# Two transformer layers: bidirectional RWKV state scan, latent attention and feed-forward

A Trainium2 kernel in Tile, and a series of changes to it. Each change is traced through the code, then its result is given.

The kernel runs two layers over 1,152 tokens, 1,024 latent and 128 context, with projections split into high and low F32R parts. In `rwkv`, nine segments pass through `rw_operands` generators (the flows), then `rw_scan` and `rw_post`, while each `slot` also advances the attention generator `mla`. A flow builds its operands, inverts small triangular blocks in `rw_solve` through `Xb` and DRAM, and completes `xz` in `rw_double` with `Q`; the scan of segment i reads that `xz`. Inside `manual_schedule` each engine follows the traced order, so the distribution of turns over i and k fixes how the pieces interleave. Tile adds the waits between accesses of one tile, and a tag's next tile waits until its slot is released.

## The inputs

The reference program's inputs, by name, type and shape:

~~~text
x_prompt: float32 [1, 128, 1024]
x_sample: float32 [1, 1024, 1024]
cache_ckv: float32 [1, 2, 128, 128]
cache_krope: float32 [1, 2, 128, 32]
state_rwkv: float32 [1, 2, 2, 4, 64, 64]
c: float32 [1, 1024]
c_ctx: float32 [1024]
ada_w: float32 [2, 1024, 6144]
ada_b: float32 [2, 6144]
w_in: float32 [2, 1024, 2080]
rw_conv: float32 [2, 3, 1152]
rw_w0: float32 [2, 2, 256]
rw_w2: float32 [2, 2, 64, 256]
rw_a0: float32 [2, 2, 256]
rw_a2: float32 [2, 2, 64, 256]
rw_g2: float32 [2, 128, 256]
rw_kk: float32 [2, 256]
rw_ka: float32 [2, 256]
rw_rk: float32 [2, 4, 64]
rw_gn_g: float32 [2, 256]
rw_gn_b: float32 [2, 256]
mla_q_norm: float32 [2, 256]
mla_q_up: float32 [2, 256, 768]
mla_kv_norm: float32 [2, 128]
mla_kv_up: float32 [2, 128, 1024]
gm_norm_g: float32 [2, 256]
gm_norm_b: float32 [2, 256]
gm_ws: float32 [2, 4, 128, 128]
gm_bs: float32 [2, 4, 128]
w_out: float32 [2, 1024, 1024]
ln1_g: float32 [2, 1024]
ln1_b: float32 [2, 1024]
ffn_w_in: float32 [2, 1024, 5632]
ffn_w_out: float32 [2, 2816, 1024]
ln2_g: float32 [2, 1024]
ln2_b: float32 [2, 1024]
~~~

## The kernel

This version passes the check below. Parts that the changes do not touch are left out, as marked.

~~~python
import math
from contextlib import ExitStack
import numpy as np
import concourse.bass as bass
import concourse.tile as tile
from concourse import mybir
F32 = mybir.dt.float32
F32R = mybir.dt.float32r
AF = mybir.ActivationFunctionType
ALU = mybir.AluOpType
AX = mybir.AxisListType
PSUM = bass.MemoryType.PSUM
DRAM = bass.MemoryType.DRAM
D = 1024
KD = D // 128
DEPTH = 2
T_LAT, T_CTX = 1024, 128
T = T_LAT + T_CTX
NT = T // 128
BLK = 384
NB = T // BLK
RW_IN = 1152
N_IN = 2080
D_FF = 2816
NF = D_FF // 128
ALPHA = (2 * DEPTH) ** 0.25
LAM = math.exp(-0.5)
MLA_SCALE = 96 ** -0.5
C = 64
VECS = [("ln1_g", 8), ("ln1_b", 8), ("ln2_g", 8), ("ln2_b", 8), ("rw_conv", 27), ("rw_w0", 4), ("rw_a0", 4),
        ("rw_kk", 2), ("rw_ka", 2), ("rw_rk", 2), ("rw_gn_g", 2), ("rw_gn_b", 2), ("mla_q_norm", 2), ("mla_kv_norm", 1)]
VOFF = {}
# ... lines 33 to 36 left out
NVEC = _o
COFF = {"ident": 0, "mask": 128, "q1": 256, "q2": 320, "bones": 384, "sel2": 512}
NCONST = 514
ZR, ZK, ZKK, ZV, ZG = (0, 3), (1, 4), (2, 5), (6, 7), 8
NK = T + 128
NQR = 128
def host_constants():
# ... lines 44 to 54 left out
    out[98, 512:514] = 1.0
    tok = np.arange(T_LAT)
    inv = (np.float32(10000.0) ** (-np.arange(8, dtype=np.float32) / np.float32(8))).astype(np.float32)
    rr, cc = (tok // 64).astype(np.float32), (tok % 64).astype(np.float32)
    ang = np.concatenate([rr[:, None] * inv, cc[:, None] * inv], -1).astype(np.float32)
    cos, sin = np.cos(ang).astype(np.float32), np.sin(ang).astype(np.float32)
    cos = np.concatenate([cos, np.ones((T_CTX, 16), np.float32)], 0)
    sin = np.concatenate([sin, np.zeros((T_CTX, 16), np.float32)], 0)
    rq = np.stack([np.tile(cos.T, (8, 1)), np.tile(sin.T, (8, 1))], 1)
    rk = np.concatenate([cos, sin], 1).reshape(NT, 128, 32).transpose(1, 0, 2)
    return {"k_consts": out, "k_ropeq": np.ascontiguousarray(rq), "k_ropek": np.ascontiguousarray(rk)}
class Net:
    def __init__(self, ctx, tc, I, O, depth=DEPTH, dbg=None):
        self.ctx, self.tc, self.nc, self.I, self.O, self.depth, self.dbg = ctx, tc, tc.nc, I, O, depth, dbg
        self.uid = 0
        self.order = (0, 1, 2)
        self.flip = 0
    def pool(self, name, side=None, space=None, bufs=1):
# ... lines 73 to 78 left out
        p = st.enter_context(self.tc.tile_pool(**kw))
        return p, st.close
    def t(self, pool, shape, tag, dt=F32, bufs=None):
        self.uid += 1
        kw = dict(tag=tag, name=f"{tag}_{self.uid}")
        if bufs:
            kw["bufs"] = bufs
        return pool.tile(shape, dt, **kw)
    def psum(self, stream="ps"):
        b = self.banks[stream]
        b.append(b.pop(0))
        return self.t(self.ps, [128, 512], f"b{b[-1]}")
    def streams(self, **banks):
        self.banks = {k: [int(b) for b in x] for k, x in banks.items()}
    def mm3(self, out, terms):
        n = len(terms)
        mm = self.nc.tensor.matmul
        for i, (ah, al, bh, bl) in enumerate(terms):
            mm(out, ah, bh, start=(i == 0), stop=False)
            mm(out, ah, bl, start=False, stop=False)
            mm(out, al, bh, start=False, stop=(i == n - 1))
    def split(self, hi, lo, src, lo_eng=None):
        self.nc.scalar.copy(hi, src)
        (lo_eng or self.nc.vector).tensor_tensor(lo, src, hi.bitcast(F32), op=ALU.subtract)
    def copy(self, out, in_):
        self.flip ^= 1
        if self.flip:
            self.nc.scalar.copy(out, in_)
        else:
            self.nc.vector.tensor_copy(out, in_)
    def rsqrt(self, out, in_, n):
        self.nc.gpsimd.tensor_tensor(out, in_, self.mhalf[:, 0:n], op=ALU.pow)
    def dump(self, name, ap):
        if self.dbg is not None and name in self.O:
            self.nc.sync.dma_start(self.O[name], ap)
    def setup(self):
        nc = self.nc
        self.const, c0 = self.pool("const")
        self.ps, c1 = self.pool("ps", space=PSUM)
        self.streams(ps="0123", bg="67", mp="45")
        self.dram, c2 = self.pool("dram", space=DRAM)
        for c in (c0, c1, c2):
            self.ctx.callback(c)
        cst = self.t(self.const, [128, NCONST], "cst")
        nc.sync.dma_start(cst, self.I["k_consts"])
        c = lambda n, w: cst[:, COFF[n]:COFF[n] + w]
        self.ident, self.mask, self.q1, self.q2, self.bones = c("ident", 128), c("mask", 128), c("q1", 64), c("q2", 64), c("bones", 128)
# ... lines 126 to 129 left out
        d = lambda shape, tag, dt=F32: self.t(self.dram, shape, tag, dt)
        self.yd = d([128, 8, T], "yd")
        self.zA = d([NT, 128, 416], "zA")
        self.zd = d([128, 9, T], "zd")
        self.sd = d([128, 2, 4, T], "sd")
        self.vtd = d([2, 2, 64, T // C, 2, 64], "vtd")
        self.vd = d([10, 128, 512], "vd")
        self.qd = d([8, 112, 2, T], "qd")
# ... lines 138 to 174 left out
    def v(self, l, name, i=0, n=1):
        o = VOFF[name] + i
        return self.vec[l][:, o:o + n]
# ... lines 178 to 213 left out
    def gate(self, l, which, c, pool):
        out = self.t(pool, [128, D], "gate")
        self.nc.gpsimd.dma_start(out, self.gd[l][which, c:c + 1].to_broadcast([128, D]))
        return out
    def mod_cols(self, l, shift):
        return self.modT[l][:, 8 * shift + 8:8 * shift + 16, :], self.modT[l][:, 8 * shift:8 * shift + 8, :]
    def mod_norm(self, l, shift, ln, lg, pool):
        s, t = self.mod_cols(l, shift)
        g, b = (self.v(lg, f"{ln}_{x}", 0, 8).rearrange("p (k o) -> p k o", o=1).to_broadcast([128, 8, 2]) for x in "gb")
        o = self.t(pool, [128, 2, 8, 2], "mn" + ln)
        self.nc.vector.tensor_tensor(o[:, 0], s, g, op=ALU.mult)
        self.nc.vector.tensor_tensor(o[:, 1], s, b, op=ALU.mult)
        self.nc.vector.tensor_tensor(o[:, 1], o[:, 1], t, op=ALU.add)
        return o[:, 0], o[:, 1]
    def hy(self):
        return self.t(self.hyp, [128, KD, BLK], "hyh", F32R, bufs=3), self.t(self.hyp, [128, KD, BLK], "hyl", F32R, bufs=3)
# ... lines 230 to 247 left out
    def raw(self, size, ring=None):
        pool, n, tag = ring or (self.w, 1, "wr")
        return self.t(pool, [128, 2 * T if tag == "fx" else 2048], tag, bufs=n)[:, 0:size]
    def load(self, src, a, b, ring=None):
        r = self.raw(a * b, ring)
        v = r.rearrange("p (a b) -> p a b", a=a)
        for dst, s in src if isinstance(src, list) else [(slice(0, b), src)]:
            self.nc.sync.dma_start(v[:, :, dst], s)
        return r
    def split_w(self, r, a, tiles=None, eng=None, parts=1):
        size = r.shape[-1]
        hi, lo = (x[:, 0:size] for x in tiles or [self.t(self.w, [128, 2048], "w", F32R) for _ in range(2)])
        self.nc.scalar.copy(hi, r)
        for i in range(parts):
            s = slice(size * i // parts, size * (i + 1) // parts)
            (eng or self.nc.gpsimd).tensor_tensor(lo[:, s], r[:, s], hi[:, s].bitcast(F32), op=ALU.subtract)
        return tuple(x.rearrange("p (a b) -> p a b", a=a) for x in (hi, lo))
    def load_split(self, src, a, b):
        return self.split_w(self.load(src, a, b), a, eng=self.nc.vector if a == KD else None)
    def w_in_chunk(self, l, c0, n):
        return self.load_split(self.I["w_in"][l, :, c0:c0 + n].rearrange("(k p) n -> p k n", p=128), KD, n)
    def tok(self, l, c0, n, fn):
        wh, wl = self.w_in_chunk(l, c0, n)
        for i in range(NT):
            p = self.psum()
            hh, hl = self.h[i // 3]
            s = slice(128 * (i % 3), 128 * (i % 3) + 128)
            self.mm3(p[:, 0:n], [(hh[:, k, s], hl[:, k, s], wh[:, k, :], wl[:, k, :]) for k in range(KD)])
            fn(i, p[:, 0:n])
    def project_a(self, l, tmp, ada=None, rows=None):
        nc = self.nc
        w = []
        def half(e):
            src = self.I["w_in"][l, 512 * e:512 * e + 512, RW_IN:RW_IN + 416].rearrange("(k p) n -> p k n", p=128)
            w.append(self.split_w(self.load(src, 4, 416), 4, eng=nc.vector))
        def part(b, ps, e):
            hh, hl = self.h[b]
            wh, wl = w[e]
            for j, p in enumerate(ps):
                s = slice(128 * j, 128 * j + 128)
                for k in range(4):
                    for n, (x, y) in enumerate(((hh, wh), (hh, wl), (hl, wh))):
                        nc.tensor.matmul(p, x[:, 4 * e + k, s], y[:, k], start=(e + k + n == 0), stop=(e == 1 and k == 3 and n == 2))
# ... lines 291 to 298 left out
        for g in groups:
            ps = {b: [self.psum("mp" if b == 1 and j and rows else "ps")[:, 0:416] for j in range(3)] for b in g}
            for e in range(2):
                if rows and g[0] == 0:
                    rows(g, e)
                for b in g:
                    part(b, ps[b], e)
                    if rows and b == e == 0:
                        ada(1, 3)
                        half(1)
# ... lines 309 to 317 left out
    def project_cols(self, l, tmp, tmp2):
# ... lines 319 to 330 left out
        def decay(m, zc):
            for d in range(2):
                for ct in range(2):
# ... lines 334 to 337 left out
                        o = x[:, b * BLK:b * BLK + BLK] if d == 0 else x[:, T - b * BLK - BLK:T - b * BLK][:, ::-1]
                        i = 4 * (m - 6) + 2 * d + ct
                        nc.scalar.activation(o, p[:, 0:BLK], AF.Tanh, scale=0.5, bias=hv[:, i:i + 1])
                    if m == 6:
                        nc.vector.tensor_scalar(x, x, 0.5, 0.5, op0=ALU.mult, op1=ALU.add)
                        y = self.t(tmp, [128, T], "kk", bufs=2)
                        for b in range(NB):
                            bs = slice(b * BLK, b * BLK + BLK)
                            nc.vector.tensor_tensor_scan(y[:, bs], smask, x[:, bs], 0.0, op0=ALU.mult, op1=ALU.add)
                        x = y
                    else:
                        nc.gpsimd.tensor_scalar(x, x, -0.5, -0.5, op0=ALU.mult, op1=ALU.add)
                    nc.scalar.dma_start(self.sd[:, d, 2 * (m - 6) + ct], x)
        def values(ct, zc):
            for d in range(2):
                x = zc
                if d == 1:
                    x = self.t(tmp, [128, T], "kk", bufs=2)
                    nc.gpsimd.tensor_copy(x, zc[:, ::-1])
                o = self.t(tmp, [128, NT, 128], "kk", bufs=2)
                for i0 in range(0, NT, 3):
                    p = self.psum("bg")
                    for i in range(3):
                        nc.tensor.transpose(p[:, 128 * i:128 * i + 128], x[:, 128 * (i0 + i):128 * (i0 + i) + 128], self.ident)
                    self.copy(o[:, i0:i0 + 3].rearrange("p a b -> p (a b)"), p[:, 0:BLK])
                for half in range(2):
                    for h in range(2):
                        nc.scalar.dma_start(self.vtd[d, h, :, half::2, ct], o[64 * half:64 * half + 64, :, 64 * h:64 * h + 64])
        for mp in (2, 3, 1, 0, 4):
            n = 256 if mp < 4 else 128
            wh, wl = self.w_in_chunk(l, 256 * mp, n)
            for mi in range(n // 128):
                m = 2 * mp + mi
                z = self.t(tmp, [128, T + 3], "zraw", bufs=2)
                nc.gpsimd.memset(z[:, 0:1], 0.0)
                nc.gpsimd.memset(z[:, T_LAT + 1:T_LAT + 2], 0.0)
                nc.gpsimd.memset(z[:, T + 2:T + 3], 0.0)
                sl = slice(128 * mi, 128 * mi + 128)
                for b in range(NB):
# ... lines 377 to 381 left out
                    else:
                        nc.scalar.copy(z[:, 1 + b * BLK:1 + T_LAT], p[:, 0:256])
                        nc.scalar.copy(z[:, 2 + T_LAT:2 + T], p[:, 256:BLK])
                zc = self.t(tmp, [128, T], "zc", bufs=2)
                w = [self.v(l, "rw_conv", 9 * i + m) for i in range(3)]
                for o, n_, d in ((0, T_LAT, 0), (T_LAT + 1, T_CTX, T_LAT)):
                    out = zc[:, d:d + n_]
                    nc.scalar.activation(out, z[:, o + 1:o + 1 + n_], AF.Copy, scale=w[1])
# ... lines 390 to 453 left out
        def take(ring):
            ring.append(ring.pop(0))
            return ring[-1]
# ... lines 457 to 603 left out
            def up(w, x0, x1):
                p = self.psum("mp")
                self.mm3(p[:, 0:BLK], [(w[0][:, k][x0].rearrange(x1), w[1][:, k][x0].rearrange(x1), zqh[:, k, bs], zql[:, k, bs]) for k in range(2)])
                return p
# ... lines 608 to 627 left out
    def mla(self, l, ap):
        nc = self.nc
        def load(h, q0, kT):
            lat = q0 < T_LAT
            nq = 512 if lat else 128
            nt = nq // 128
            x_ = "" if lat else "c"
            t = q_tiles[x_].pop(0)
            q_tiles[x_].append(t)
            nc.scalar.dma_start(t[0:112].bitcast(F32), self.qd[h, :, :, q0:q0 + nq])
            qT = t[:, 0], t[:, 1]
            mx = self.t(ap, [128, 4, 3], "mx" + x_, bufs=3)
            m = 128 if lat else 132
            def score(p, i, k0, n):
                nc.tensor.matmul(p[:, 0:n], qT[0][:, 128 * i:128 * i + 128], kT[0][:, k0:k0 + n], start=True, stop=True)
            def wide(i, c):
                p = self.psum("as")
                score(p, i, 512 * c, 512)
                nc.vector.tensor_reduce(mx[:, i, c:c + 1], p, axis=AX.X, op=ALU.max)
            def narrow():
                p = self.psum("as")
                for i in range(nt):
                    score(p[:, 128 * i:], i, T if lat else T_LAT, 128)
                nc.vector.tensor_reduce(mx[:, 0:nt, 2] if lat else eye[:, m:m + 1], p[:, 0:nq].rearrange("p (i k) -> p i k", i=nt), axis=AX.X, op=ALU.max)
                if lat:
                    nc.vector.tensor_reduce(eye[:, m:m + nt], mx[:, 0:nt], axis=AX.X, op=ALU.max)
            def last():
                p = self.psum("as")
                for i in range(nt):
                    nc.tensor.matmul(p[0:97, 128 * i:128 * i + 128], eye[:, m + i - 96:m + i + 1], eye[:, 0:128], start=True, stop=True)
                nc.scalar.mul(qT[0][96:97, 0:nq], p[96:97, 0:nq], -1.0)
            steps = [lambda i=i, c=c: wide(i, c) for i in range(nt) for c in range(2)] if lat else []
            return qT, [*steps, narrow, last]
        def scores(kT, qT, kt_, nq, P):
            ks = slice(128 * kt_, 128 * kt_ + 128)
            p = self.psum("as")
            self.mm3(p[:, 0:nq], [(kT[0][:, ks], kT[1][:, ks], qT[0], qT[1])])
            nc.scalar.activation(P[:, 0:nq], p[:, 0:nq], AF.Exp, scale=MLA_SCALE)
        def finish(h, q0, nq, po, acc):
            w = min(nq, 256)
            parts = range(nq // w)
            r = slice(0, 64 * len(parts))
            o = self.t(ap, [128, 256], "o", bufs=2)
            nc.scalar.copy(o[r, 0:w], po[r, 0:w])
            yield
            p = self.psum("as")
            for i in parts:
                nc.tensor.matmul(p[64 * i:64 * i + 64, 0:w], ones, acc[:, w * i:w * i + w], start=True, stop=True)
            rc = self.t(ap, [128, 256], "rc")
            nc.vector.reciprocal(rc[r, 0:w], p[r, 0:w])
            nc.gpsimd.tensor_tensor(o[r, 0:w], rc[r, 0:w], o[r, 0:w], op=ALU.mult)
            yield
            c = slice(64 * (h % 2), 64 * (h % 2) + 64)
            for i in parts:
                nc.scalar.dma_start(self.yd[c, 2 + h // 2, q0 + w * i:q0 + w * i + w], o[64 * i:64 * i + 64, 0:w])
        def head(h):
            kT = k_tiles[h % 2]
            nc.scalar.dma_start(kT[0:64].bitcast(F32), self.kd[h])
            return kT[:, 0], kT[:, 1]
        def values(h):
            vts[h] = self.t(ap, [128, 10, 64], "vt", bufs=2)
            nc.scalar.dma_start(vts[h], self.vd[:, :, 64 * h:64 * h + 64].rearrange("g p n -> p g n"))
        eye = self.t(ap, [128, 133], "eye", F32R)
        nc.vector.tensor_copy(eye[:, 0:128], self.ident)
        ones = self.t(ap, [128, 64], "ones")
        nc.vector.memset(ones, 1.0)
        q_tiles = {x: [self.t(ap, [NQR, 2, nq], f"qT{x}{i}", F32R) for i in range(n)] for x, nq, n in (("", 512, 3), ("c", 128, 2))}
        k_tiles = [self.t(ap, [NQR, 2, NK], f"kT{i}", F32R) for i in range(2)]
        for n, t in enumerate([k_tiles[0], q_tiles[""][0], q_tiles[""][1], q_tiles["c"][0], k_tiles[1], q_tiles[""][2], q_tiles["c"][1]]):
            (nc.gpsimd if n % 2 else nc.vector).memset(t[96:128].bitcast(F32), 0.0)
        for t in k_tiles:
            nc.vector.memset(t[96:97, 0].bitcast(F32), 1.0)
            nc.sync.dma_start(t[64:96].bitcast(F32), self.krd)
        units = [(h, q) for h in range(8) for q in ([0], [T_LAT, 512])]
        heads, vts, blocks, late = {}, {}, [], []
        self.written = 0
        def prepare(n):
            if n >= len(units):
                return []
            h, qs = units[n]
            if h not in heads:
                heads[h] = head(h)
            blocks.append([(q0, *load(h, q0, heads[h])) for q0 in qs])
            *w, narrow, last = blocks[n][-1][2]
            steps = [w[0:2], w[2:4], w[4:6], [w[6], w[7], narrow], [last]]
            for g, f in enumerate(blocks[n][0][2] if len(qs) > 1 else []):
                steps[g + 1].append(f)
            return steps
        for x in prepare(0):
# ... lines 717 to 719 left out
        values(0)
        yield
        before = None
        for n, (h, _) in enumerate(units):
# ... lines 724 to 726 left out
            kT, vt = heads[h], vts[h]
            q0, qT, _ = blocks[n][-1]
            acc = self.t(ap, [128, 512], "acc", bufs=2)
            po, Ps = [], {}
            for g, kts in enumerate(([0, 1], [2, 3], [4, 5], [6, 7], [9])):
                if g == 1 and n % 2 == 0 and h < 7:
                    values(h + 1)
                todo = steps[g] if g < len(steps) else []
                for k in kts:
                    P = Ps[k] = self.t(ap, [128, 512], "P", bufs=4)
# ... lines 737 to 741 left out
                    todo = todo[1:]
                ctx = blocks[n][0] if g == 4 and len(blocks[n]) > 1 else None
                if ctx:
                    accc = self.t(ap, [128, 128], "accc", bufs=2)
                    scores(kT, ctx[1], 8, 128, accc)
                for f in todo:
                    f()
                yield
                if before:
                    before()
                def products(h=h, q0=q0, vt=vt, acc=acc, po=po, Ps=Ps, kts=kts, ctx=ctx):
                    if not po:
                        po.append(self.psum("po"))
                    for k in kts:
                        for i in range(2):
                            nc.tensor.matmul(po[0][64 * i:64 * i + 64, 0:256], vt[:, k], Ps[k][:, 256 * i:256 * i + 256], start=(k == 0), stop=(k == 9))
                    if kts[-1] == 9:
                        late.append(finish(h, q0, 512, po[0], acc))
                        next(late[-1])
                    if ctx:
                        pc = self.psum("as")
                        nc.tensor.matmul(pc[0:64, 0:128], vt[:, 8], accc[:, 0:128], start=True, stop=True)
                        late.append(finish(h, ctx[0], 128, pc, accc))
                        next(late[-1])
                before = products
                for f in late[:g]:
                    next(f, None)
                if g == 3:
                    self.written = n
                    late.clear()
                yield
            carry = steps[5:7]
        before()
        for f in late:
            for _ in range(2):
                next(f, None)
    def rwkv(self, l, rp, other):
        nc = self.nc
        g2 = self.t(rp, [128, 256], "rg2")
        nc.gpsimd.dma_start(g2, self.I["rw_g2"][l])
        hv = self.t(rp, [128, 4], "rhv")
        nc.vector.tensor_scalar(hv[:, 0:2], self.v(l, "rw_ka", 0, 2), -1.0, None, op0=ALU.mult)
        nc.vector.tensor_scalar(hv[:, 2:4], self.v(l, "rw_ka", 0, 2), -1.0, 1.0, op0=ALU.mult, op1=ALU.add)
        brk = self.t(rp, [128, 2, 128], "brk")
        for ct in range(2):
            nc.vector.tensor_scalar(brk[:, ct], self.bones, self.v(l, "rw_rk", ct), None, op0=ALU.mult)
        Q = self.t(rp, [128, 8, 64], "Q")
        nc.gpsimd.memset(Q, 0.0)
        Xb = self.t(rp, [64, 2, 256], "Xb")
        nc.gpsimd.memset(Xb[:, 0], 0.0)
        nc.gpsimd.memset(Xb[:, 0, 0:256:17], 1.0)
# ... lines 793 to 802 left out
        Y = self.t(rp, [128, NT, 2, 128], "Y")
        segs = [(T_LAT, 0, True)] + [(128 * i, T_CTX + 128 * i, False) for i in range(8)]
        n = len(segs)
        kept = [{} for _ in segs]
        flow = [self.rw_operands(segs[i], rp, hv, Q, Xb, self.xbd[i % 4], kept[i]) for i in range(n)]
        def turn(g):
            return lambda: next(g, None)
        def slot(first, work):
            next(other, None)
            for f in first:
                f()
            next(other, None)
            for f in work:
                f()
        def end_of_context():
            p = self.psum("rc")
            for d in range(2):
                for ct in range(2):
                    nc.tensor.transpose(p[0:64, 128 * (2 * d + ct):128 * (2 * d + ct) + 128], state[True][:, ct, d, :], self.ident)
            so = self.t(rp, [64, 512], "so")
            nc.vector.tensor_copy(so, p[0:64])
            nc.sync.dma_start(self.O["o_state"][0, l].rearrange("d h v k -> v (d h) k"), so.rearrange("p (a k) -> p a k", k=64))
        for _ in range(6):
            next(flow[0])
        next(other)
        E = mybir.EngineType
        with self.tc.manual_schedule(engines={E.PE, E.DVE, E.Activation, E.Pool, E.SP}):
            post, posts = [], []
            for i in range(-2, n):
                scan = self.rw_scan(segs[i], rp, Y, state, **kept[i]) if i >= 0 else iter(())
                ends = [turn(p) for p in posts]
                posts = [self.rw_post(l, b, rp, Y, g2, brk) for b in post]
                post = []
                for k in range(6):
                    first, work = [turn(p) for p in posts], [turn(scan)]
                    if 0 <= i + 2 < n:
                        work.append(turn(flow[i + 2]))
                    if 0 <= i + 3 < n:
                        (first if k == 2 else work).append(turn(flow[i + 3]))
                    if 0 <= i + 1 < n and k != 1:
                        (first if k > 1 else work).append(turn(flow[i + 1]))
                    if (i, k) == (1, 2):
                        first.insert(0, end_of_context)
                    slot(first, work + (ends if k == 0 else []))
                if i == 0:
                    post.append(8)
                if i >= 5:
                    post += [8 - i, i - 1]
            ends = [turn(p) for p in posts]
            posts = [self.rw_post(l, b, rp, Y, g2, brk) for b in post]
            for k in range(7):
                slot([], [turn(p) for p in posts] + (ends if k == 0 else []))
    def rw_operands(self, seg, rp, hv, Q, Xb, xd, kept):
        nc = self.nc
        t0, f0, is_ctx = seg
        n = 128
        rows = (slice(0, 64), slice(64, 128))
        ch = lambda a: a.rearrange("p c (j t) -> p c j t", t=C)
        cc = lambda a: a.rearrange("p (j c) t -> p c j t", j=2)
        UV = self.t(rp, [128, 2, 2, 4, 64], "UV", bufs=4)
        zs, vs, stores = [], [], []
        for d in range(2):
            lo = t0 if d == 0 else T - f0 - n
            tn, fn = slice(lo, lo + n), slice(t0, t0 + n) if d == 0 else slice(f0, f0 + n)
            sz = self.t(rp, [128, 4, 128], "szin", bufs=2)
            nc.sync.dma_start(sz, self.sd[:, d, :, fn])
            z = self.t(rp, [128, 6, 128], "zin", bufs=2)
            nc.sync.dma_start(z, self.zd[:, 0:6, tn])
            zs.append((tn, z, sz))
            vs.append(fn.start // C)
        yield
        for d in range(2):
            for h in range(2):
                nc.sync.dma_start(UV[rows[h], h, d], self.vtd[d, h, :, vs[d]:vs[d] + 2].rearrange("p j c v -> p (j c) v"))
        yield
        AR, BK = {}, {}
        EP = self.t(rp, [128, 2, 4], "EP", bufs=4)
        M1 = self.t(rp, [128, 2, 4, 2, 128], "M1", bufs=3)
        BT = self.t(rp, [128, 2, 4, 2, 64], "BT", bufs=3)
        ops = []
        for d, (tn, z, sz) in enumerate(zs):
            rev = (lambda a: a) if d == 0 else (lambda a: a[..., ::-1])
            r, k, kk = (rev(z[:, i:i + 4:3]) for i in range(3))
            cu, ta = sz[:, 0:2], sz[:, 2:4]
            pb = self.t(rp, [128, 4, C + 1], f"PB{d}")
            nc.gpsimd.memset(pb[:, :, 0:1], 1.0)
# ... lines 889 to 894 left out
            nc.gpsimd.tensor_tensor(ta, ta, kk, op=ALU.mult)
            ops.append((r, k, kk, ta, pb, ip, kd))
        yield
        for d, (r, k, kk, ta, pb, ip, kd) in enumerate(ops):
            ar = self.t(rp, [128, 4, 128], f"AR{d}", bufs=4)
# ... lines 900 to 906 left out
            nc.vector.tensor_tensor(cc(bk[:, :, 64:128]), ch(ta), ch(ip), op=ALU.mult)
            yield
        for d, (r, k, kk, ta, pb, ip, kd) in enumerate(ops):
            nc.gpsimd.tensor_tensor(cc(BK[d][64:128, :, 128:192]), ch(kd[64:128]), ch(ip[64:128]), op=ALU.mult)
        for d, (r, k, kk, ta, pb, ip, kd) in enumerate(ops):
            rk = self.t(rp, [128, 2, 128], "pr_r", bufs=2)
            nc.gpsimd.tensor_tensor((lambda a: a if d == 0 else a[..., ::-1])(rk), kd, r, op=ALU.mult)
            stores.append((self.rkd[:, 2 * d:2 * d + 2, zs[d][0]], rk))
        kept.update(AR=AR, EP=EP, UV=UV, M1=M1, BT=BT)
        yield
        bks = (slice(0, 128), slice(64, 192))
        for j in range(2):
# ... lines 919 to 923 left out
            for h in range(2):
                m = M1[:, h, 2 * j:2 * j + 2].rearrange("p c u t -> p (c u) t")
                nc.scalar.copy(m, ps[h])
                nc.gpsimd.tensor_tensor(m, m, self.mask.rearrange("p (o t) -> p o t", o=1).to_broadcast([128, 4, 128]), op=ALU.mult)
            yield
        ps = [self.psum("ra") for _ in range(2)]
        for cj in range(4):
# ... lines 931 to 936 left out
        for a, b in stores:
            nc.sync.dma_start(a, b)
        yield from self.rw_solve(rp, M1, Xb, xd, kept)
        yield from self.rw_double(rp, M1, kept["xz"], Q)
    def rw_solve(self, rp, M1, Xb, xd, kept):
        nc = self.nc
# ... lines 943 to 946 left out
        for g in range(2):
            nc.sync.dma_start(full(ltd[g]), M1[rows[g], 1 - g, :, :, 0:64].rearrange("p c u t -> p (c u) t"))
        yield
        Db = self.t(rp, [64, 16, 16], "Db", bufs=2)
        nc.sync.dma_start(Db, diag(ltd))
        yield
        X, D = Xb[:, 0], Db.rearrange("p a b -> p (a b)")
        def at(a, o, *dims):
            return bass.AP(a.tensor, a.offset + o, [a.ap[0], *([x, y] for x, y in dims)])
        nc.vector.tensor_copy(at(X, 16, (34, 8)), at(D, 1, (34, 8)))
        for s in (2, 4, 8):
            b = 8 // s
            q = self.t(rp, [64, 64], "Xq")
            for x in range(2):
                pr = self.t(rp, [64, 512], "pr_x")
                if x == 0:
                    l, m = (D, s, 34 * s, 1, 0, 16), (X, 0, 34 * s, 0, 1, 16)
                    o = q[:, 0:s * s * b]
                else:
                    l, m = (X, 17 * s, 34 * s, 16, 0, 1), (q, 0, s * s, 0, 1, s)
                    o = at(X, 16 * s, (34 * s, b), (16, s), (1, s))
                def part(a, o, sb, si, sj, sk):
                    if s == 2:
                        return [at(a, o + j * sj, (sb, b), (si, s), (sk, s)) for j in range(s)]
                    return [at(a, o + i * sb, (si, s), (sj, s), (sk, s)) for i in range(b)]
                for p_, l_, m_ in zip(part(pr, 0, s ** 3, s * s, s, 1), part(*l), part(*m)):
                    nc.vector.tensor_tensor(p_, l_, m_, op=ALU.mult)
                nc.vector.tensor_reduce(o, pr[:, 0:s ** 3 * b].rearrange("p (a k) -> p a k", k=s), axis=AX.X, op=ALU.add)
            if s == 4:
                yield
        Xs, Xt = (Xb[:, x].rearrange("p (a b) -> p a b", a=16) for x in range(2))
        nc.vector.tensor_copy(Xt, Xs.rearrange("p a b -> p b a"))
        for x, y in enumerate((Xs, Xt)):
            nc.sync.dma_start(diag(xd[x]), y)
        yield
        xz = kept["xz"] = self.t(rp, [128, 2, 8, 64], "xz", bufs=3)
        for x in range(2):
            for g in range(2):
                nc.sync.dma_start(xz[rows[g], x], full(xd[x, g]))
        yield
    def rw_double(self, rp, M1, xz, Q):
        nc = self.nc
        rows = (slice(0, 64), slice(64, 128))
        L = lambda j, rg, g, c: M1[rg, 1 - g, j // 2, j % 2, c]
        half = lambda a, h: a.rearrange("p j (b h t) -> p j b h t", b=2, h=2)[:, :, :, h]
        jg = [(j, g) for j in range(8) for g in range(2)]
        def bank():
            return self.psum("ra")[:, 0:256].rearrange("p (j b t) -> p j b t", b=2, t=16)
# ... lines 995 to 998 left out
        nc.vector.tensor_tensor(half(Q, 0), p, m.to_broadcast([128, 8, 2, 16]), op=ALU.mult)
        yield
        p = self.psum("ra").rearrange("p (x j b t) -> p x j b t", x=2, b=2, t=16)
        for j, g in jg:
            nc.tensor.matmul(p[rows[g], 0, j], xz[rows[g], 1, j], half(Q[rows[g]], 0)[:, j], start=True, stop=True)
            nc.tensor.matmul(p[rows[g], 1, j], Q[rows[g], j], half(xz[rows[g], 1], 1)[:, j], start=True, stop=True)
        for x in range(2):
            nc.vector.tensor_tensor(half(xz[:, x], x), half(xz[:, x], x), p[:, x], op=ALU.add)
        yield
        A, B = ([slice(64 * g + o, 64 * g + o + 32) for g in range(2)] for o in (0, 32))
        q = self.psum("ra")[:, 0:256].rearrange("p (j t) -> p j t", t=32)
# ... lines 1010 to 1012 left out
        for g in range(2):
            nc.scalar.copy(Q2[B[g]], q[B[g]])
        yield
        q = self.psum("ra")[:, 0:256].rearrange("p (j t) -> p j t", t=32)
        for j, g in jg:
# ... lines 1018 to 1020 left out
    def rw_scan(self, seg, rp, Y, state, AR, EP, UV, M1, BT, xz):
        nc = self.nc
        t0, f0, is_ctx = seg
        X2 = xz[:, 1].rearrange("p (c u) t -> p c u t", u=2)
        rows = (slice(0, 64), slice(64, 128))
        oth = (slice(64, 128), slice(0, 64))
        gu = [(g, ct, u, rows[g]) for ct in range(2) for u in range(2) for g in range(2)]
        p4 = lambda p: p[:, 0:256].rearrange("p (c u t) -> p c u t", c=2, u=2)
        for j in range(2):
            S = state[is_ctx]
            p = p4(self.psum("rc"))
            for g, ct, u, rg in gu:
                h, ro, cj = 1 - g, oth[g], 2 * j + ct
                nc.tensor.matmul(p[rg, ct, u], M1[ro, h, cj, u, 0:64], UV[ro, h, u, cj, :], start=True, stop=(S is None))
                if S is not None:
                    nc.tensor.matmul(p[rg, ct, u], AR[u][ro, cj, 0:64], S[ro, ct, u, :], start=False, stop=True)
            R = self.t(rp, [128, 2, 2, 64], "R", bufs=2)
            nc.scalar.copy(R, p)
            yield
            p = p4(self.psum("rc"))
            for g, ct, u, rg in gu:
                nc.tensor.matmul(p[rg, ct, u], X2[rg, 2 * j + ct, u, :], R[rg, ct, u, :], start=True, stop=True)
            js = slice(2 * j, 2 * j + 2)
            nc.scalar.copy(UV[0:64, 1, :, js].rearrange("p u c v -> p c u v"), p[0:64])
            nc.scalar.copy(UV[64:128, 0, :, js].rearrange("p u c v -> p c u v"), p[64:128])
            yield
            p = self.psum("rc")
            ps_, po = (p[:, a:a + 256].rearrange("p (c u t) -> p c u t", c=2, u=2) for a in (0, 256))
            for h, ct, u, rg in gu:
                nc.tensor.matmul(ps_[rg, ct, u], BT[:, h, 2 * j + ct, u, :], UV[:, h, u, 2 * j + ct, :], start=True, stop=True, skip_group_check=True)
            for n, (h, ct, u, rg) in enumerate(gu):
                nc.tensor.matmul(po[rg, ct, u], UV[:, h, u, 2 * j + ct, :], M1[:, h, 2 * j + ct, u, 64:128], start=(n < 2 or S is None), stop=(S is None), skip_group_check=True)
            if S is not None:
                for h, ct, u, rg in gu:
                    nc.tensor.matmul(po[rg, ct, u], S[rg, ct, u, :], AR[u][rg, 2 * j + ct, 64:128], start=False, stop=True, skip_group_check=True)
            Sn = self.t(rp, [128, 2, 2, 64], "S", bufs=3)
            pc = EP[:, :, 2 * j:2 * j + 2].rearrange("p u (c o) -> p c u o", o=1).to_broadcast([128, 2, 2, 64])
            if S is not None:
                tmp = self.t(rp, [128, 2, 2, 64], "St")
                nc.vector.tensor_tensor(tmp, ps_, S, op=ALU.add)
                nc.vector.tensor_tensor(Sn, tmp, pc, op=ALU.mult)
            else:
                nc.vector.tensor_tensor(Sn, ps_, pc, op=ALU.mult)
            state[is_ctx] = Sn
            tf = t0 + C * j
            tb = T - f0 - C * j - C
            yf, yb = (Y[:, a // 128, :, a % 128:a % 128 + C] for a in (tf, tb))
            if (tf < 512) if not is_ctx else (j == 0):
                nc.scalar.copy(yf, po[:, :, 0])
                nc.scalar.copy(yb, po[:, :, 1, ::-1])
            else:
                nc.vector.tensor_tensor(yf, yf, po[:, :, 0], op=ALU.add)
                nc.vector.tensor_tensor(yb, yb, po[:, :, 1, ::-1], op=ALU.add)
            if j == 0:
                yield
    def rw_post(self, l, b, rp, Y, g2, brk):
        nc = self.nc
        y = Y[:, b]
        s = slice(128 * b, 128 * b + 128)
        rk = self.t(rp, [128, 4, 128], "po_rk", bufs=2)
        vg = self.t(rp, [128, 3, 128], "po_v", bufs=2)
        nc.sync.dma_start(rk, self.rkd[:, :, s])
        nc.sync.dma_start(vg, self.zd[:, 6:9, s])
        yield
        def bank():
            return self.psum("ra")[:, 0:256].rearrange("p (c t) -> p c t", c=2)
        def tmp(tag):
            return self.t(rp, [128, 2, 128], tag, bufs=2)
        p = bank()
        nc.tensor.matmul(p, self.bones, y, start=True, stop=True)
        yc = tmp("po_y")
        nc.vector.scalar_tensor_tensor(yc, p, -1.0 / 64, y, op0=ALU.mult, op1=ALU.add)
        sq = tmp("po_t")
        nc.scalar.activation(sq, yc, AF.Square)
        yield
        p = self.psum("ra")
        for ct in range(2):
            nc.tensor.matmul(p[:, 2 * ct:2 * ct + 2], sq[:, ct], self.bones[:, 0:128:64], start=True, stop=True)
        q = self.t(rp, [128, 4], "po_q", bufs=2)
        nc.vector.tensor_scalar(q, p[:, 0:4], 1.0 / 64, 64e-5, op0=ALU.mult, op1=ALU.add)
        self.rsqrt(q, q, 4)
        wide = tmp("po_t")
        nc.gpsimd.tensor_copy(wide.rearrange("p c (h o) -> p (c h) o", o=64), q.rearrange("p (c o) -> p c o", o=1).to_broadcast([128, 4, 64]))
        yield
        p = bank()
        for ct in range(2):
            nc.tensor.matmul(p[:, ct], wide[:, ct], self.ident, start=True, stop=True)
        nc.vector.tensor_tensor(yc, yc, p, op=ALU.mult)
        for ct in range(2):
            nc.vector.tensor_scalar(yc[:, ct], yc[:, ct], self.v(l, "rw_gn_g", ct), self.v(l, "rw_gn_b", ct), op0=ALU.mult, op1=ALU.add)
        yield
        p = bank()
        for ct in range(2):
# ... lines 1114 to 1116 left out
        nc.vector.tensor_tensor(q, p, vg[:, 0:2], op=ALU.mult)
        nc.gpsimd.tensor_tensor(yc, yc, q, op=ALU.add)
        yield
        p = bank()
        for ct in range(2):
            nc.tensor.matmul(p[:, ct], g2[:, 128 * ct:128 * ct + 128], vg[:, 2], start=True, stop=True)
        nc.vector.tensor_tensor(yc, yc, p, op=ALU.mult)
        yield
        nc.sync.dma_start(self.yd[:, 0:2, s], yc)
    def ln_rows(self, l, name, pool, factor=None, tag="lngb", bufs=None):
        nc = self.nc
        gb = self.t(pool, [128, 2, D], tag, bufs=bufs)
        for x, n in enumerate("gb"):
            nc.gpsimd.dma_start(gb[:, x], self.I[f"{name}_{n}"][l:l + 1].to_broadcast([128, D]))
        if factor is not None:
            nc.gpsimd.tensor_scalar(gb, gb, factor, None, op0=ALU.mult)
        return gb
# ... lines 1134 to 1202 left out
    def x_tile(self, i):
        return self.I["x_sample"][0, 128 * i:128 * i + 128] if i < 8 else self.I["x_prompt"][0]
    def ffn_chunk(self, l, f):
        w = self.I["ffn_w_in"][l]
        src = [(slice(128 * g, 128 * g + 128), w[:, g * D_FF + 128 * f:g * D_FF + 128 * f + 128].rearrange("(k p) n -> p k n", p=128)) for g in range(2)]
        return self.load(src, KD, 256)
    def ffn(self, l, lnp, extra, first):
        nc = self.nc
        accp, close_acc = self.pool("acc", "right")
# ... lines 1212 to 1215 left out
        def chunk_in(f):
            if f < NF - 1:
                h = [self.t(fp, [128, T], x, F32R, bufs=3) for x in ("hidh", "hidl")]
            else:
                x = self.t(lnp, [128, 2 * T], "fx", F32R)
                h = [x[:, 0:T], x[:, T:2 * T]]
            hid[f] = (*h, self.split_w(self.ffn_chunk(l, f), KD) if f else first())
        def chunk_out(f):
            return self.load_split(w_out[128 * f:128 * f + 256].rearrange("(k p) n -> p k n", p=128), 2, D)
# ... lines 1225 to 1316 left out
    def open_span(self):
        self.hyp, c0 = self.pool("hy", "left")
        self.w, c1 = self.pool("w", "left", bufs=4)
        self.adp, c2 = self.pool("ada", "left")
        self.span = [c2, c1, c0]
    def run(self):
# ... lines 1323 to 1331 left out
        def first_ada(*ns):
            for n in ns:
                self.ada(0, n, ap, ring=ring, rows=4)
# ... lines 1335 to 1342 left out
        for l in range(self.depth):
# ... lines 1344 to 1370 left out
            E = mybir.EngineType
# ... lines 1372 to 1380 left out
            def ring():
                self.flop ^= 1
                return (rp, 1, "wr") if self.flop else None
            def load_w(n):
                raw[n] = self.load(self.I["w_out"][l, :, 256 * n:256 * n + 256].rearrange("(k p) n -> p k n", p=128), KD, 256, ring())
                if n < 3:
                    ws[n] = self.split_w(raw[n], KD, [self.t(wp, [128, 2048], f"wo{x}", F32R) for x in range(2)] if n == 2 else None, nc.vector)
# ... lines 1388 to 1416 left out
            f = [self.t(lnp, [128, 2 * T], "fx", F32R)]
            def first():
                return self.split_w(r, KD, [*f, self.t(self.w, [128, 2048], "w", F32R)], nc.vector, 4)
            self.w_out(l, lnp, y, ws, gate, cols, wp)
# ... lines 1421 to 1426 left out
            def extra(i):
                if i == 0 and nl < self.depth:
                    self.load_vecs(nl, self.adp)
                for a in todo[:2 if len(todo) > 10 - i else 1]:
                    self.ada(*a, self.adp, ring=(lnp, 1, "fx"))
                    todo.pop(0)
# ... lines 1433 to 1436 left out
def build(tc, I, O, depth=DEPTH, dbg=None):
    with ExitStack() as ctx:
        Net(ctx, tc, I, O, depth, dbg).run()
_INS = ['x_prompt', 'x_sample', 'cache_ckv', 'cache_krope', 'state_rwkv', 'c', 'c_ctx', 'ada_w', 'ada_b', 'w_in', 'rw_conv',
# ... lines 1441 to 1443 left out
_OUTS = {"o_prompt": (1, T_CTX, D), "o_sample": (1, T_LAT, D), "o_ckv": (1, DEPTH, T_CTX, 128), "o_krope": (1, DEPTH, T_CTX, 32),
         "o_state": (1, DEPTH, 2, 4, 64, 64)}
def kernel(**inputs):
# ... lines 1447 to 1454 left out
    for name, a in arrays.items():
        I[name[3:-5]] = nc.dram_tensor(name, a.shape, mybir.dt.from_np(a.dtype), kind="ExternalInput").ap()
    for name, shape in _OUTS.items():
        O[name] = nc.dram_tensor(f"{name}_dram", shape, F32, kind="ExternalOutput").ap()
# ... lines 1459 to 1463 left out
~~~

## The check

Each version is built for the chip and then run in the instruction-level simulator with its race detector on. The run must end, and the outputs must be finite and agree with the reference within bounds. A version can fail by a data race (a PSUM bank conflict among them), a semaphore race, a deadlock, NaN or inf, wrong values, a read of memory that it has not written, or a refusal by the build. The simulator fills memory that was never written with NaN and refuses most reads of bytes that still belong to an earlier tile. Tile gives a tile its slot at its first write; tiles of one tag take their slots in the order in which the code first writes them, while other ready work may be reordered; a deadlock over slots is found when the kernel is built.

## Change 1, to the kernel above

~~~diff
--- before.py
+++ after.py
@@ -679,7 +679,7 @@
             yield
             c = slice(64 * (h % 2), 64 * (h % 2) + 64)
             for i in parts:
-                nc.scalar.dma_start(self.yd[c, 2 + h // 2, q0 + w * i:q0 + w * i + w], o[64 * i:64 * i + 64, 0:w])
+                nc.gpsimd.dma_start(self.yd[c, 2 + h // 2, q0 + w * i:q0 + w * i + w], o[64 * i:64 * i + 64, 0:w])
         def head(h):
             kT = k_tiles[h % 2]
             nc.scalar.dma_start(kT[0:64].bitcast(F32), self.kd[h])
@@ -694,9 +694,9 @@
         q_tiles = {x: [self.t(ap, [NQR, 2, nq], f"qT{x}{i}", F32R) for i in range(n)] for x, nq, n in (("", 512, 3), ("c", 128, 2))}
         k_tiles = [self.t(ap, [NQR, 2, NK], f"kT{i}", F32R) for i in range(2)]
         for n, t in enumerate([k_tiles[0], q_tiles[""][0], q_tiles[""][1], q_tiles["c"][0], k_tiles[1], q_tiles[""][2], q_tiles["c"][1]]):
-            (nc.gpsimd if n % 2 else nc.vector).memset(t[96:128].bitcast(F32), 0.0)
+            nc.gpsimd.memset(t[96:128].bitcast(F32), 0.0)
         for t in k_tiles:
-            nc.vector.memset(t[96:97, 0].bitcast(F32), 1.0)
+            nc.gpsimd.memset(t[96:97, 0].bitcast(F32), 1.0)
             nc.sync.dma_start(t[64:96].bitcast(F32), self.krd)
         units = [(h, q) for h in range(8) for q in ([0], [T_LAT, 512])]
         heads, vts, blocks, late = {}, {}, [], []
~~~

The change moves the stores of `finish` into `self.yd` from the Activation queue to the Pool queue and puts all start-up memsets of `q_tiles` and `k_tiles` on Pool. Two things are to be checked: whether each store reads `o` after the Pool multiply and before that slot's next `nc.scalar.copy`, and whether row 96 of each `k_tiles` tile ends at 1.0 over the zero fill.

In `finish`, `nc.scalar.copy(o[r, 0:w], po[r, 0:w])` writes `o`, the Pool multiply rewrites it one step later, and the store reads it one step after that. Multiply and store touch the same tile, so Tile makes the store wait for the multiply's completion. A unit makes one finisher, or two with a context block, copied at g = 0 of the next unit, or after the loop for the last unit. `for f in late[:g]:` brings the first to its store at g = 2 and the second at g = 3. The following copies come at g = 0 of the unit after. Two `o` slots therefore suffice, and each reuse waits for a store already traced.

The zero fills of `k_tiles` are entries 0 and 4 of the list, and the fills with 1.0 follow that loop. `t[96:97, 0]` lies inside `t[96:128]`, so Tile orders the two writes. The Trainium skill's "GPSIMD Engine Reference" gives partitions 96 to 111 to one core, so the same core writes row 96 both times. The later loads touch rows 0 to 95 only, and row 96 of half 0 stays at 1.0.

Verdict: it passes the check.

Result: the version passed the check.

## Change 2, to the kernel above

~~~diff
--- before.py
+++ after.py
@@ -106,6 +106,9 @@
             self.nc.scalar.copy(out, in_)
         else:
             self.nc.vector.tensor_copy(out, in_)
+    def both(self, a, b):
+        assert [list(x) for x in a.ap] == [list(x) for x in b.ap]
+        return bass.AP(a.tensor, a.offset, [a.ap[0], [b.offset - a.offset, 2], *a.ap[1:]])
     def rsqrt(self, out, in_, n):
         self.nc.gpsimd.tensor_tensor(out, in_, self.mhalf[:, 0:n], op=ALU.pow)
     def dump(self, name, ap):
@@ -347,7 +350,8 @@
                         x = y
                     else:
                         nc.gpsimd.tensor_scalar(x, x, -0.5, -0.5, op0=ALU.mult, op1=ALU.add)
-                    nc.scalar.dma_start(self.sd[:, d, 2 * (m - 6) + ct], x)
+                    for a, e, o in [(0, T, 0)] if d == 0 else [(0, T_CTX, T_LAT), (T_CTX, T, 0)]:
+                        nc.scalar.dma_start(self.sd[:, d, 2 * (m - 6) + ct, o:o + e - a], x[:, a:e])
         def values(ct, zc):
             for d in range(2):
                 x = zc
@@ -777,6 +781,7 @@
                 next(f, None)
     def rwkv(self, l, rp, other):
         nc = self.nc
+        next(other)
         g2 = self.t(rp, [128, 256], "rg2")
         nc.gpsimd.dma_start(g2, self.I["rw_g2"][l])
         hv = self.t(rp, [128, 4], "rhv")
@@ -824,10 +829,11 @@
             nc.sync.dma_start(self.O["o_state"][0, l].rearrange("d h v k -> v (d h) k"), so.rearrange("p (a k) -> p a k", k=64))
         for _ in range(6):
             next(flow[0])
-        next(other)
         E = mybir.EngineType
         with self.tc.manual_schedule(engines={E.PE, E.DVE, E.Activation, E.Pool, E.SP}):
             post, posts = [], []
+            for _ in range(2):
+                slot([], [])
             for i in range(-2, n):
                 scan = self.rw_scan(segs[i], rp, Y, state, **kept[i]) if i >= 0 else iter(())
                 ends = [turn(p) for p in posts]
@@ -836,11 +842,12 @@
                 for k in range(6):
                     first, work = [turn(p) for p in posts], [turn(scan)]
                     if 0 <= i + 2 < n:
-                        work.append(turn(flow[i + 2]))
+                        for part in (first, work) if k > 3 else (first if k == 3 else work,):
+                            part.append(turn(flow[i + 2]))
                     if 0 <= i + 3 < n:
                         (first if k == 2 else work).append(turn(flow[i + 3]))
                     if 0 <= i + 1 < n and k != 1:
-                        (first if k > 1 else work).append(turn(flow[i + 1]))
+                        first.append(turn(flow[i + 1]))
                     if (i, k) == (1, 2):
                         first.insert(0, end_of_context)
                     slot(first, work + (ends if k == 0 else []))
@@ -861,19 +868,19 @@
         cc = lambda a: a.rearrange("p (j c) t -> p c j t", j=2)
         UV = self.t(rp, [128, 2, 2, 4, 64], "UV", bufs=4)
         zs, vs, stores = [], [], []
+        szs = self.t(rp, [128, 2, 4, 128], "szin")
+        nc.sync.dma_start(szs.rearrange("p d a t -> p (d a) t"), self.sd[:, :, :, t0:t0 + n].rearrange("p d a t -> p (d a) t"))
         for d in range(2):
             lo = t0 if d == 0 else T - f0 - n
-            tn, fn = slice(lo, lo + n), slice(t0, t0 + n) if d == 0 else slice(f0, f0 + n)
-            sz = self.t(rp, [128, 4, 128], "szin", bufs=2)
-            nc.sync.dma_start(sz, self.sd[:, d, :, fn])
+            tn = slice(lo, lo + n)
             z = self.t(rp, [128, 6, 128], "zin", bufs=2)
             nc.sync.dma_start(z, self.zd[:, 0:6, tn])
-            zs.append((tn, z, sz))
-            vs.append(fn.start // C)
-        yield
-        for d in range(2):
-            for h in range(2):
-                nc.sync.dma_start(UV[rows[h], h, d], self.vtd[d, h, :, vs[d]:vs[d] + 2].rearrange("p j c v -> p (j c) v"))
+            zs.append((tn, z, szs[:, d]))
+            vs.append((t0 if d == 0 else f0) // C)
+        yield
+        for h in range(2):
+            v = [self.vtd[d, h, :, vs[d]:vs[d] + 2].rearrange("p j c v -> p (j c v)") for d in range(2)]
+            nc.sync.dma_start(UV[rows[h], h].rearrange("p d a v -> p d (a v)"), self.both(*v))
         yield
         AR, BK = {}, {}
         EP = self.t(rp, [128, 2, 4], "EP", bufs=4)
@@ -972,8 +979,8 @@
                 for p_, l_, m_ in zip(part(pr, 0, s ** 3, s * s, s, 1), part(*l), part(*m)):
                     nc.vector.tensor_tensor(p_, l_, m_, op=ALU.mult)
                 nc.vector.tensor_reduce(o, pr[:, 0:s ** 3 * b].rearrange("p (a k) -> p a k", k=s), axis=AX.X, op=ALU.add)
-            if s == 4:
-                yield
+                if s == 8 and x == 0 or s < 8 and x == 1:
+                    yield
         Xs, Xt = (Xb[:, x].rearrange("p (a b) -> p a b", a=16) for x in range(2))
         nc.vector.tensor_copy(Xt, Xs.rearrange("p a b -> p b a"))
         for x, y in enumerate((Xs, Xt)):
@@ -1088,7 +1095,7 @@
             return self.t(rp, [128, 2, 128], tag, bufs=2)
         p = bank()
         nc.tensor.matmul(p, self.bones, y, start=True, stop=True)
-        yc = tmp("po_y")
+        yc = self.t(rp, [128, 2, 128], "po_y", bufs=4)
         nc.vector.scalar_tensor_tensor(yc, p, -1.0 / 64, y, op0=ALU.mult, op1=ALU.add)
         sq = tmp("po_t")
         nc.scalar.activation(sq, yc, AF.Square)
~~~

The change rotates the d = 1 half of `self.sd`, merges the `szin` and `UV` loads, adds yields in `rw_solve`, reassigns `flow` turns, starts `mla` earlier and gives `po_y` four buffers. Two things are to be checked: whether the merged loads fetch the same tokens for both directions, and whether every `flow` finishes `xz` before `rw_scan` reads it, without interleaving on `Xb` or `Q`.

For d = 1, column f of `x` is token T-1-f. The stores put `x[:, 0:128]` at columns 1024 to 1151 and `x[:, 128:1152]` at 0 to 1023. Segment (1024, 0) needs f = 0, now at 1024; segment (128i, 128 + 128i) needs f = 128 + 128i, now at 128i. Both are t0, so `t0:t0 + n` serves both directions. `vtd` is not rotated: `vs` still holds t0 // C and f0 // C, and `both` steps from one offset to the other, fetching the same 256 elements per row and direction.

The printed yields run 8 times in `rw_operands`, 7 in `rw_solve` and 3 in `rw_double`, hence 19 pieces. The turns are 6 from `flow[i + 3]`, 3 + 1 + 4 = 8 from `flow[i + 2]` and 5 from `flow[i + 1]`, also 19. Flow m ends at i = m - 1, k = 5; its scan starts at i = m. It uses `Xb` in pieces 11 to 14 (i = m - 2, k = 4 and 5) and `Q` in pieces 16 and 17 (i = m - 1, k = 2 and 3). Flow m + 1 comes to each one i later, so no two flows use either at once. It also loads the single `szin` tile in its piece 1, traced after piece 6 of flow m, which is past that flow's last printed use of `sz`.

Verdict: it passes the check.

Result: the version passed the check.

## Change 3, on top of change 2

~~~diff
--- before.py
+++ after.py
@@ -683,7 +683,7 @@
             yield
             c = slice(64 * (h % 2), 64 * (h % 2) + 64)
             for i in parts:
-                nc.scalar.dma_start(self.yd[c, 2 + h // 2, q0 + w * i:q0 + w * i + w], o[64 * i:64 * i + 64, 0:w])
+                nc.gpsimd.dma_start(self.yd[c, 2 + h // 2, q0 + w * i:q0 + w * i + w], o[64 * i:64 * i + 64, 0:w])
         def head(h):
             kT = k_tiles[h % 2]
             nc.scalar.dma_start(kT[0:64].bitcast(F32), self.kd[h])
@@ -698,9 +698,9 @@
         q_tiles = {x: [self.t(ap, [NQR, 2, nq], f"qT{x}{i}", F32R) for i in range(n)] for x, nq, n in (("", 512, 3), ("c", 128, 2))}
         k_tiles = [self.t(ap, [NQR, 2, NK], f"kT{i}", F32R) for i in range(2)]
         for n, t in enumerate([k_tiles[0], q_tiles[""][0], q_tiles[""][1], q_tiles["c"][0], k_tiles[1], q_tiles[""][2], q_tiles["c"][1]]):
-            (nc.gpsimd if n % 2 else nc.vector).memset(t[96:128].bitcast(F32), 0.0)
+            nc.gpsimd.memset(t[96:128].bitcast(F32), 0.0)
         for t in k_tiles:
-            nc.vector.memset(t[96:97, 0].bitcast(F32), 1.0)
+            nc.gpsimd.memset(t[96:97, 0].bitcast(F32), 1.0)
             nc.sync.dma_start(t[64:96].bitcast(F32), self.krd)
         units = [(h, q) for h in range(8) for q in ([0], [T_LAT, 512])]
         heads, vts, blocks, late = {}, {}, [], []
~~~

The change issues the stores of `finish` into `self.yd` from Pool instead of Activation and runs all the zero and one fills of `q_tiles` and `k_tiles` on Pool. Two things are to be checked: whether the Pool order under `manual_schedule` lets each store wait for `o` without a circular wait, and whether every fill lands before the first `score` matmul reads rows 96 to 127.

A finisher's multiply is traced before its store, both on Pool. The Trainium skill's "DMA: Bandwidth & Descriptors" says that a semaphore wait is taken by the issuing sequencer, so the store holds Pool until the multiply, which is ahead of it, completes. What waits on the store through `o` is a later `nc.scalar.copy` into its slot. At most two finishers start in a unit, at g = 0; their stores are traced at g = 2 and g = 3, before the next unit's copies. With two slots, no instruction ahead of a store needs a tile that the store frees, and no circle closes.

The list names all seven tiles: two of `k_tiles`, three wide and two context `q_tiles`. All fills are traced before `prepare(0)`. `score` reads all 128 rows of `qT[0]` and `kT[0]`. In k, rows 0 to 95 come from loads and 96 to 127 from fills; in q, the load covers rows 0 to 111 and the fill leaves 112 to 127. The matmul overlaps these writes, so Tile makes PE wait for them.

Verdict: it passes the check.

Result: the version passed the check.

## Change 4, on top of change 3

~~~diff
--- before.py
+++ after.py
@@ -979,8 +979,8 @@
                 for p_, l_, m_ in zip(part(pr, 0, s ** 3, s * s, s, 1), part(*l), part(*m)):
                     nc.vector.tensor_tensor(p_, l_, m_, op=ALU.mult)
                 nc.vector.tensor_reduce(o, pr[:, 0:s ** 3 * b].rearrange("p (a k) -> p a k", k=s), axis=AX.X, op=ALU.add)
-                if s == 8 and x == 0 or s < 8 and x == 1:
-                    yield
+            if s == 4:
+                yield
         Xs, Xt = (Xb[:, x].rearrange("p (a b) -> p a b", a=16) for x in range(2))
         nc.vector.tensor_copy(Xt, Xs.rearrange("p a b -> p b a"))
         for x, y in enumerate((Xs, Xt)):
@@ -1095,7 +1095,7 @@
             return self.t(rp, [128, 2, 128], tag, bufs=2)
         p = bank()
         nc.tensor.matmul(p, self.bones, y, start=True, stop=True)
-        yc = self.t(rp, [128, 2, 128], "po_y", bufs=4)
+        yc = tmp("po_y")
         nc.vector.scalar_tensor_tensor(yc, p, -1.0 / 64, y, op0=ALU.mult, op1=ALU.add)
         sq = tmp("po_t")
         nc.scalar.activation(sq, yc, AF.Square)
~~~

The change returns `rw_solve` to a single yield inside its doubling loop and `po_y` to two buffers, leaving the turns handed to `flow` as they are. Two things are to be checked: whether the pieces that now run in earlier turns keep successive flows apart on `Q`, `Xb` and the three `xz` slots, and whether both old `po_y` tiles are stored before `rw_post` writes new ones.

With one yield in the loop, `rw_solve` has 5 yields and a flow 8 + 5 + 3 + 1 = 17 pieces, against 19 turns; `next(g, None)` makes the last two empty. Flow m runs pieces 1 to 6 at i = m - 3 and 7 to 14 at i = m - 2, with 11 and 12 at k = 4 and 13 and 14 at k = 5. Pieces 15, 16 and 17 fall at i = m - 1, k = 0, 2 and 3. `Xb` is used in pieces 11 and 12, always one i apart between flows. `Q` is used in pieces 14 and 15; flow m leaves it at i = m - 1, k = 0, and flow m + 1 enters at k = 5. `xz` is first written at i = m - 2, k = 5, and last read by the scan at i = m, k = 4. Its slot returns to flow m + 3 at i = m + 1, k = 5, so three slots are enough.

`rw_post` has 7 pieces, and at most two run together. Six fall in one i; the seventh, the store of `yc`, is in `ends` at the next k = 0. New `po_y` tiles are first written in piece 2, at k = 1, after both stores. Two buffers hold.

Verdict: it passes the check.

Result: the version passed the check.

## Change 5, on top of change 3

~~~diff
--- before.py
+++ after.py
@@ -781,7 +781,6 @@
                 next(f, None)
     def rwkv(self, l, rp, other):
         nc = self.nc
-        next(other)
         g2 = self.t(rp, [128, 256], "rg2")
         nc.gpsimd.dma_start(g2, self.I["rw_g2"][l])
         hv = self.t(rp, [128, 4], "rhv")
~~~

The change removes the `next(other)` at the top of `rwkv`, so the set-up part of `mla` is first traced inside `manual_schedule` by the empty slots. Two things are to be checked: whether that set-up, in fixed engine order after the first six `flow[0]` pieces, builds without a circular wait, and whether `mla`, now one step later, still writes all of `self.yd` before it is read.

The set-up runs from `eye` to the first `yield` of `mla`, now traced by the first `slot([], [])`. `eye`, `ones`, the five q tiles and the two k tiles each have a tag of their own, and in the printed lines `mx` and `vt` are at their first tile, so none waits for a slot to be freed. Fills wait on nothing in `mla` but earlier fills, the q load follows its fill, `score` follows both, and the reductions follow `score`. Each printed `psum("as")` tile is read out within the step that takes it. The first six pieces of `flow[0]` read nothing from `mla`. Every wait points to an instruction traced earlier, so engines in traced order close no circle.

`rwkv` now calls `next` on `other` 4 + 132 + 14 = 150 times, against 151 in the version it starts from. The printed yields of `mla` run 1 + 16 · 5 · 2 = 161 times and its last stores follow them, so the code after `rwkv` must carry it on. The kernel above hands that same code a generator advanced only 1 + 132 + 14 = 147 times. Here it resumes three pieces further on, losing none, and `yd` is completed before its reader.

Verdict: it passes the check.

Result: the version passed the check.

## Change 6, on top of change 1

~~~diff
--- before.py
+++ after.py
@@ -106,6 +106,9 @@
             self.nc.scalar.copy(out, in_)
         else:
             self.nc.vector.tensor_copy(out, in_)
+    def both(self, a, b):
+        assert [list(x) for x in a.ap] == [list(x) for x in b.ap]
+        return bass.AP(a.tensor, a.offset, [a.ap[0], [b.offset - a.offset, 2], *a.ap[1:]])
     def rsqrt(self, out, in_, n):
         self.nc.gpsimd.tensor_tensor(out, in_, self.mhalf[:, 0:n], op=ALU.pow)
     def dump(self, name, ap):
@@ -347,7 +350,8 @@
                         x = y
                     else:
                         nc.gpsimd.tensor_scalar(x, x, -0.5, -0.5, op0=ALU.mult, op1=ALU.add)
-                    nc.scalar.dma_start(self.sd[:, d, 2 * (m - 6) + ct], x)
+                    for a, e, o in [(0, T, 0)] if d == 0 else [(0, T_CTX, T_LAT), (T_CTX, T, 0)]:
+                        nc.scalar.dma_start(self.sd[:, d, 2 * (m - 6) + ct, o:o + e - a], x[:, a:e])
         def values(ct, zc):
             for d in range(2):
                 x = zc
@@ -777,6 +781,7 @@
                 next(f, None)
     def rwkv(self, l, rp, other):
         nc = self.nc
+        next(other)
         g2 = self.t(rp, [128, 256], "rg2")
         nc.gpsimd.dma_start(g2, self.I["rw_g2"][l])
         hv = self.t(rp, [128, 4], "rhv")
@@ -824,10 +829,11 @@
             nc.sync.dma_start(self.O["o_state"][0, l].rearrange("d h v k -> v (d h) k"), so.rearrange("p (a k) -> p a k", k=64))
         for _ in range(6):
             next(flow[0])
-        next(other)
         E = mybir.EngineType
         with self.tc.manual_schedule(engines={E.PE, E.DVE, E.Activation, E.Pool, E.SP}):
             post, posts = [], []
+            for _ in range(2):
+                slot([], [])
             for i in range(-2, n):
                 scan = self.rw_scan(segs[i], rp, Y, state, **kept[i]) if i >= 0 else iter(())
                 ends = [turn(p) for p in posts]
@@ -836,7 +842,8 @@
                 for k in range(6):
                     first, work = [turn(p) for p in posts], [turn(scan)]
                     if 0 <= i + 2 < n:
-                        work.append(turn(flow[i + 2]))
+                        for part in (first, work) if k > 3 else (first if k == 3 else work,):
+                            part.append(turn(flow[i + 2]))
                     if 0 <= i + 3 < n:
                         (first if k == 2 else work).append(turn(flow[i + 3]))
                     if 0 <= i + 1 < n and k != 1:
@@ -972,8 +979,8 @@
                 for p_, l_, m_ in zip(part(pr, 0, s ** 3, s * s, s, 1), part(*l), part(*m)):
                     nc.vector.tensor_tensor(p_, l_, m_, op=ALU.mult)
                 nc.vector.tensor_reduce(o, pr[:, 0:s ** 3 * b].rearrange("p (a k) -> p a k", k=s), axis=AX.X, op=ALU.add)
-            if s == 4:
-                yield
+                if s == 8 and x == 0 or s < 8 and x == 1:
+                    yield
         Xs, Xt = (Xb[:, x].rearrange("p (a b) -> p a b", a=16) for x in range(2))
         nc.vector.tensor_copy(Xt, Xs.rearrange("p a b -> p b a"))
         for x, y in enumerate((Xs, Xt)):
@@ -1088,7 +1095,7 @@
             return self.t(rp, [128, 2, 128], tag, bufs=2)
         p = bank()
         nc.tensor.matmul(p, self.bones, y, start=True, stop=True)
-        yc = tmp("po_y")
+        yc = self.t(rp, [128, 2, 128], "po_y", bufs=4)
         nc.vector.scalar_tensor_tensor(yc, p, -1.0 / 64, y, op0=ALU.mult, op1=ALU.add)
         sq = tmp("po_t")
         nc.scalar.activation(sq, yc, AF.Square)
~~~

The change stores the d = 1 half of `self.sd` in rotated order, adds an unused `both`, adds yields in `rw_solve` with extra `flow` turns, starts `mla` earlier and gives `po_y` four buffers. Two things are to be checked: whether `rw_operands`, reading `self.sd[:, d, :, fn]`, finds each d = 1 token where `project_cols` stores it, and whether the turns complete `xz` before `rw_scan` reads it.

For d = 1, `decay` fills `x` backwards, so column f holds token T-1-f. The new stores move `x[:, 0:128]` to columns 1024 to 1151 of `self.sd` and `x[:, 128:1152]` to columns 0 to 1023. `rw_operands` still reads `self.sd[:, d, :, fn]`, where `fn` for d = 1 is `slice(f0, f0 + n)`. For context, f0 = 0: columns 0 to 127 now hold tokens 1023 to 896, not 1151 to 1024. Latent segment i reads from 128 + 128i and gets the values of segment i + 1; the last one, at f0 = 1024, gets the context's.

The `zin` loads and the `vtd` loads still address the right tokens, so `cu` and `ta` are paired with foreign keys and values. The numbers are finite, but every backward scan decays wrongly: the d = 1 part of `o_state` is wrong, and so is the latent sum in `Y` that feeds `yd`.

The turns are not at fault. 8 + 7 + 3 yields make 19 pieces, and 6 + 8 + 5 = 19 turns finish `xz` at i = m - 1, k = 5. `both` is never called. The misplaced read gives wrong outputs.

Verdict: it gives wrong values.

Result: the version gave wrong values.

~~~text
output 0 (1, 128, 1024): relative error 1.908e-02 (under 2e-2 is asked for); farthest at (0, 59, 857): 0.8594808578491211 for 1.1080679893493652
output 1 (1, 1024, 1024): relative error 4.935e-02 (under 2e-2 is asked for); farthest at (0, 147, 511): 0.8841203451156616 for 2.818854570388794
output 2 (1, 2, 128, 128): relative error 8.593e-03 (under 2e-2 is asked for); farthest at (0, 1, 9, 61): -1.198801040649414 for -1.1248425245285034
output 3 (1, 2, 128, 32): relative error 8.632e-03 (under 2e-2 is asked for); farthest at (0, 1, 38, 0): -0.6358625888824463 for -0.7091558575630188
output 4 (1, 2, 2, 4, 64, 64): relative error 6.460e-02 (under 2e-2 is asked for); farthest at (0, 0, 1, 2, 34, 53): 2.9766626358032227 for 1.935160756111145
~~~

## Change 7, on top of change 3

~~~diff
--- before.py
+++ after.py
@@ -847,7 +847,7 @@
                     if 0 <= i + 3 < n:
                         (first if k == 2 else work).append(turn(flow[i + 3]))
                     if 0 <= i + 1 < n and k != 1:
-                        first.append(turn(flow[i + 1]))
+                        (first if k > 1 else work).append(turn(flow[i + 1]))
                     if (i, k) == (1, 2):
                         first.insert(0, end_of_context)
                     slot(first, work + (ends if k == 0 else []))
~~~

The change moves the `flow[i + 1]` turn at k = 0 from `first` to the end of `work`, behind the scan and the turns of `flow[i + 2]` and `flow[i + 3]`. Two things are to be checked: whether the `xz` loads, now queued on SP behind the `szin` and `zin` loads, avoid a circular wait, and whether `rw_double` still completes `xz` before `rw_scan` reads `X2`.

At k = 0, `work` now holds the scan, piece 7 of `flow[i + 2]`, piece 1 of `flow[i + 3]` and then piece 15 of `flow[i + 1]`. SP therefore issues one `szin` and two `zin` loads before the four `xz` loads. Within `rwkv`, for their slots those first loads can wait only for the previous owner, `flow[i + 2]`, whose printed uses of `sz` and `z` end in piece 6, traced by k = 5 of the preceding i. The `xz` loads need the `xd` stores of piece 14, also traced at that k = 5. Their slot, one of three, was last read by a scan two values of i earlier. The consumers of these loads come in later k, so no reader that frees `szin` or `zin` stands behind them and no circle closes.

For segment m, piece 15 stays at i = m - 1, k = 0. Pieces 16 to 19 follow in `first` at k = 2, 3, 4 and 5, and 6 + 8 + 5 = 19 turns still cover the 19 pieces. The scan that reads `X2 = xz[:, 1]` starts at i = m. Tile makes its matmuls wait for the writes of `rw_double`, all traced before it.

Verdict: it passes the check.

Result: the version passed the check.
